# Causal 31-tap depthwise convolution rebuilt on even and odd phases (fast FIR), with a phase-split GLU buffer and new working areas

A Trainium2 kernel in raw Bass, reviewed for correctness before it was run.

## The reference

~~~python
import jax, jax.numpy as jnp
from jax import lax
import numpy as np
D_MODEL = 1024
BATCH = 1
SEQ = 2048
DEPTH = 1
CHUNK = 64
D_MIX = D_MODEL
HEAD_DIM = 64
D_ATTN = D_MIX // 2
N_Q_HEADS = D_ATTN // HEAD_DIM
N_KV_HEADS = 2
Q_PER_KV = N_Q_HEADS // N_KV_HEADS
WINDOW = 128
WINDOW_CHUNKS = WINDOW // CHUNK
ROPE_THETA = 500000.0
ROPE_DIM = HEAD_DIM // 4
D_CONV = D_MIX - D_ATTN
CONV_WIDTH = 31
D_FF = 2816
FFN_CONV_WIDTH = 3
LN_EPS = 1e-5
ALPHA = (2.0 * DEPTH) ** 0.25
BETA = (8.0 * DEPTH) ** -0.25
Q_END = N_Q_HEADS * HEAD_DIM
K_END = Q_END + N_KV_HEADS * HEAD_DIM
V_END = K_END + N_KV_HEADS * HEAD_DIM
D_IN = V_END + 2 * D_CONV
MAX_POS_OFFSET = 100000
kernel_name = "hymba_conformer_swa_sink_convffn_deepnorm"
def layer_norm(x, g, b):
    xf = x.astype(jnp.float32)
    mu = jnp.mean(xf, axis=-1, keepdims=True)
    var = jnp.mean(jnp.square(xf - mu), axis=-1, keepdims=True)
    y = (xf - mu) * lax.rsqrt(var + LN_EPS)
    return (y * g.astype(jnp.float32) + b.astype(jnp.float32)).astype(x.dtype)
def causal_depthwise_conv(x, w, b):
    k = w.shape[0]
    y = lax.conv_general_dilated(
        x, w[:, None, :].astype(x.dtype), window_strides=(1,), padding=[(k - 1, 0)],
        dimension_numbers=('NWC', 'WIO', 'NWC'), feature_group_count=x.shape[-1])
    return y + b.astype(x.dtype)
def partial_rotary(x, positions):
    half = ROPE_DIM // 2
    inv_freq = jnp.float32(ROPE_THETA) ** (-jnp.arange(half, dtype=jnp.float32) / half)
    ang = positions.astype(jnp.float32)[..., None] * inv_freq
    cos = jnp.cos(ang)[:, :, None, :]
    sin = jnp.sin(ang)[:, :, None, :]
    xr = x[..., :ROPE_DIM].astype(jnp.float32)
    x1, x2 = xr[..., :half], xr[..., half:]
    rot = jnp.concatenate([x1 * cos - x2 * sin, x2 * cos + x1 * sin], axis=-1).astype(x.dtype)
    return jnp.concatenate([rot, x[..., ROPE_DIM:]], axis=-1)
def swa_gqa_with_sinks(q, k, v, sinks):
    B, S = q.shape[0], q.shape[1]
    nc = S // CHUNK
    qc = q.reshape(B, nc, CHUNK, N_KV_HEADS, Q_PER_KV, HEAD_DIM)
    def band(t):
        tc = t.reshape(B, nc, CHUNK, N_KV_HEADS, HEAD_DIM)
        tp = jnp.pad(tc, ((0, 0), (WINDOW_CHUNKS - 1, 0), (0, 0), (0, 0), (0, 0)))
        return jnp.concatenate([tp[:, j:j + nc] for j in range(WINDOW_CHUNKS)], axis=2)
    kb, vb = band(k), band(v)
    scores = jnp.einsum('bcqhgd,bckhd->bchgqk', qc, kb,
                        preferred_element_type=jnp.float32) * (HEAD_DIM ** -0.5)
    key_chunk = (jnp.arange(nc)[:, None] - (WINDOW_CHUNKS - 1)
                 + jnp.arange(WINDOW)[None, :] // CHUNK)
    valid = (key_chunk >= 0)[None, :, None, None, None, :]
    scores = jnp.where(valid, scores, jnp.finfo(jnp.float32).min)
    sink = jnp.broadcast_to(
        sinks.astype(jnp.float32).reshape(N_KV_HEADS, Q_PER_KV)[None, None, :, :, None, None],
        scores.shape[:-1] + (1,))
    probs = jax.nn.softmax(jnp.concatenate([scores, sink], axis=-1), axis=-1)[..., :WINDOW]
    out = jnp.einsum('bchgqk,bckhd->bcqhgd', probs.astype(v.dtype), vb)
    return out.reshape(B, S, N_Q_HEADS * HEAD_DIM)
def conformer_conv(u, conv_w, conv_b, ln_g, ln_b):
    a, gate = jnp.split(u, 2, axis=-1)
    h = a * jax.nn.sigmoid(gate)
    h = causal_depthwise_conv(h, conv_w, conv_b)
    h = layer_norm(h, ln_g, ln_b)
    return jax.nn.silu(h)
def conv_gated_mlp(h, w_up, conv_w, conv_b, w_down):
    z = causal_depthwise_conv(h @ w_up, conv_w, conv_b)
    g, val = jnp.split(z, 2, axis=-1)
    return (jax.nn.gelu(g, approximate=False) * val) @ w_down
def setup_inputs(seed: int = 0) -> dict:
    key = jax.random.key(seed)
    ks = jax.random.split(key, 20)
    f32 = jnp.float32
    L = DEPTH
    def nrm(k, shape, scale):
        return jax.random.normal(k, shape, f32) * scale
    x = jax.random.normal(ks[0], (BATCH, SEQ, D_MODEL), f32)
    offsets = jax.random.randint(ks[1], (BATCH, 1), 0, MAX_POS_OFFSET, dtype=jnp.int32)
    positions = offsets + jnp.arange(SEQ, dtype=jnp.int32)[None, :]
    in_ln_g = 1.0 + nrm(ks[2], (D_MODEL,), 0.02)
    in_ln_b = nrm(ks[3], (D_MODEL,), 0.02)
    col_scale = jnp.concatenate([jnp.ones((K_END,), f32),
                                 jnp.full((V_END - K_END,), BETA, f32),
                                 jnp.ones((D_IN - V_END,), f32)])
    w_in = nrm(ks[4], (L, D_MODEL, D_IN), D_MODEL ** -0.5) * col_scale
    sinks = nrm(ks[5], (L, N_Q_HEADS), 0.5)
    conv_w = nrm(ks[6], (L, CONV_WIDTH, D_CONV), CONV_WIDTH ** -0.5)
    conv_b = nrm(ks[7], (L, D_CONV), 0.02)
    conv_ln_g = 1.0 + nrm(ks[8], (L, D_CONV), 0.02)
    conv_ln_b = nrm(ks[9], (L, D_CONV), 0.02)
    w_o = nrm(ks[10], (L, D_MIX, D_MODEL), BETA * D_MIX ** -0.5)
    ln1_g = 1.0 + nrm(ks[11], (L, D_MODEL), 0.02)
    ln1_b = nrm(ks[12], (L, D_MODEL), 0.02)
    w_up = nrm(ks[13], (L, D_MODEL, 2 * D_FF), D_MODEL ** -0.5)
    ffn_conv_w = nrm(ks[14], (L, FFN_CONV_WIDTH, 2 * D_FF), FFN_CONV_WIDTH ** -0.5)
    ffn_conv_b = nrm(ks[15], (L, 2 * D_FF), 0.02)
    w_down = nrm(ks[16], (L, D_FF, D_MODEL), BETA * D_FF ** -0.5)
    ln2_g = 1.0 + nrm(ks[17], (L, D_MODEL), 0.02)
    ln2_b = nrm(ks[18], (L, D_MODEL), 0.02)
    return {"x": x, "positions": positions, "in_ln_g": in_ln_g, "in_ln_b": in_ln_b,
            "w_in": w_in, "sinks": sinks, "conv_w": conv_w, "conv_b": conv_b,
            "conv_ln_g": conv_ln_g, "conv_ln_b": conv_ln_b, "w_o": w_o,
            "ln1_g": ln1_g, "ln1_b": ln1_b, "w_up": w_up, "ffn_conv_w": ffn_conv_w,
            "ffn_conv_b": ffn_conv_b, "w_down": w_down, "ln2_g": ln2_g, "ln2_b": ln2_b}
def reference(x, positions, in_ln_g, in_ln_b, w_in, sinks, conv_w, conv_b,
              conv_ln_g, conv_ln_b, w_o, ln1_g, ln1_b, w_up, ffn_conv_w,
              ffn_conv_b, w_down, ln2_g, ln2_b):
    B, S, _ = x.shape
    h = layer_norm(x, in_ln_g, in_ln_b)
    for l in range(DEPTH):
        proj = h @ w_in[l]
        q, k, v, u = jnp.split(proj, [Q_END, K_END, V_END], axis=-1)
        q = partial_rotary(q.reshape(B, S, N_Q_HEADS, HEAD_DIM), positions)
        k = partial_rotary(k.reshape(B, S, N_KV_HEADS, HEAD_DIM), positions)
        v = v.reshape(B, S, N_KV_HEADS, HEAD_DIM)
        attn = swa_gqa_with_sinks(q, k, v, sinks[l])
        conv = conformer_conv(u, conv_w[l], conv_b[l], conv_ln_g[l], conv_ln_b[l])
        mix = jnp.concatenate([attn, conv], axis=-1) @ w_o[l]
        h = layer_norm(ALPHA * h + mix, ln1_g[l], ln1_b[l])
        ffn = conv_gated_mlp(h, w_up[l], ffn_conv_w[l], ffn_conv_b[l], w_down[l])
        h = layer_norm(ALPHA * h + ffn, ln2_g[l], ln2_b[l])
    return h
_drawn_inputs = setup_inputs
def setup_inputs(seed=0):
    import zlib
    import numpy as np
    out = dict(_drawn_inputs(seed))
    spreads = {}
    factors = {'in_ln_b': 2.818,
     'sinks': 64.0,
     'conv_b': 6.649,
     'conv_ln_g': 8.0,
     'conv_ln_b': 21.428,
     'ln1_g': 2.698,
     'ln1_b': 2.759,
     'ffn_conv_b': 6.421,
     'ln2_g': 8.2,
     'ln2_b': 8.342}
    for name, (base, spread) in spreads.items():
        noise = np.random.default_rng([zlib.crc32(name.encode()), seed]).standard_normal(out[name].shape)
        drawn = base * np.exp(spread * noise) if base else spread * noise
        out[name] = __import__('jax').numpy.asarray(drawn.astype(out[name].dtype))
    for name, factor in factors.items():
        out[name] = (out[name] * factor).astype(out[name].dtype)
    return out
~~~

## The kernel before

This version passed the check below.

Parts that the change does not touch are left out, as marked.

~~~python
from contextlib import ExitStack
import numpy as np
import concourse.bass as bass
from concourse import mybir
F32 = mybir.dt.float32
F32R = mybir.dt.float32r
I32 = mybir.dt.int32
ALU = mybir.AluOpType
ACT = mybir.ActivationFunctionType
AX = mybir.AxisListType
P = 128
SEQ = 2048
D = 1024
HEAD = 64
CHUNK = 64
NQ, NKV = 8, 2
QKV = (NQ + 2 * NKV) * HEAD
DC = 512
TAPS = 31
HALO = TAPS - 1
ACT_TAPS = 9
DFF = 2816
FTAPS = 3
EPS = 1e-5
ROT = HEAD // 4
ROPE_THETA = 500000.0
ALPHA = 2.0 ** 0.25
KT = D // P
NT = SEQ // P
BLK = 512
NB = SEQ // BLK
RB = BLK // P
CT = DC // P
QT = QKV // P
FT = DFF // P
HALF = FT // 2
STREAM = [("a", 0), ("gate", 0)]
# ... lines 38 to 40 left out
IN_TILES = [{"a": QT, "gate": QT + CT, "qkv": 0}[_kind] + _j for _kind, _j in STREAM]
PAR_TAPS = 0
PAR_CB = PAR_TAPS + CT * TAPS
PAR_LNG = PAR_CB + CT
PAR_LNB = PAR_LNG + CT
PAR_FTAPS = PAR_LNB + CT
PAR_FB = PAR_FTAPS + 2 * FT * FTAPS
PAR_SINK = PAR_FB + 2 * FT
PAR_N = PAR_SINK + NKV * 4
CON_ID, CON_ROT, CON_ONES, CON_FREQ = 0, P, 2 * P, 3 * P
CON_N = 3 * P + 4
TWO_PI = 2 * np.pi
# ... lines 53 to 55 left out
ROUND = 1.5 * 2.0 ** 23
BELOW_PI = 3.1415925
class Count:
    def __init__(self, sem, eng):
        self.sem, self.eng, self.base, self.n = sem, eng, 0, 0
    def inc(self, ins):
        ins.then_inc(self.sem, 1)
        self.n += 1
        return self.n
    def wait(self, n=None):
        self.eng.wait_ge(self.sem, self.base + (self.n if n is None else n))
def row_to_all(ap):
    return ap.rearrange("(o n) -> o n", o=1).broadcast_to([P, ap.shape[0]])
def refine_rstd(nc, chain, rstd, v, y, t):
    chain.wait()
    chain.inc(nc.vector.tensor_tensor(t, y, y, ALU.mult))
    chain.wait()
    chain.inc(nc.vector.scalar_tensor_tensor(out=t, in0=t, scalar=-0.5, in1=v, op0=ALU.mult, op1=ALU.mult))
    chain.wait()
    chain.inc(nc.vector.scalar_tensor_tensor(out=rstd, in0=t, scalar=1.5, in1=y, op0=ALU.add, op1=ALU.mult))
def phase_project(nc, x, positions, ln_g, ln_b, w_tiles, par, con, h_scr, qkv_scr, conv_scr, trig_scr):
    ctx = ExitStack()
    with ctx:
        def sb(name, shape, dt=F32):
            return ctx.enter_context(nc.sbuf_tensor(name, shape, dt))
        used = []
        def sem(name):
            used.append(ctx.enter_context(nc.semaphore(name)))
            return used[-1]
        hT_hi = sb("a_hT_hi", [P, KT, SEQ], F32R)
        hT_lo = sb("a_hT_lo", [P, KT, SEQ], F32R)
        w_raw = sb("a_w_raw", [P, 2, KT, P])
        w_hi = sb("a_w_hi", [P, 2, KT, P], F32R)
        w_lo = sb("a_w_lo", [P, 2, KT, P], F32R)
        glu = sb("a_glu", [P, 2, HALO + SEQ])
        sig = sb("a_sig", [P, BLK])
        q_out = sb("a_q_out", [P, 2, BLK])
        spare = sb("a_spare", [P, D])
        xs = sb("a_xs", [P, RB, D])
        hs = [glu[:, 1, 0:D], glu[:, 1, D:2 * D], q_out[:, :, :].rearrange("p s t -> p (s t)"), spare[:]]
        prod = spare[:].rearrange("p (s t) -> p s t", s=2)
        conv_out = xs[:, :, :].rearrange("p (s a) d -> p s (a d)", s=2)
        gb = sb("a_gb", [P, 2, D])
        g_bc, b_bc = gb[:, 0, :], gb[:, 1, :]
        part = gb[:, :, :].rearrange("p s t -> p (s t)")
        ident = sb("a_ident", [P, P])
        taps = sb("a_taps", [P, CT, TAPS])
        cbias = sb("a_cbias", [P, CT])
        stat = sb("a_stat", [P, RB, 2, 6])
        mv = sb("a_mv", [P, RB, 2])
        vs = sb("a_vs", [P, 5, RB])
        veps, root, inv, tmp, rstd = (vs[:, k, :] for k in range(5))
        nmr = sb("a_nmr", [P, RB])
        ang, turns, freq = sb("a_ang", [P, P]), sb("a_turns", [P, P]), sb("a_freq", [P, 4])
        trig = sb("a_trig", [P, 3, P])
        pos = sb("a_pos", [P, P], I32)
        half_pi = sb("a_half_pi", [P, 1])
        mm = [ctx.enter_context(nc.psum_tensor(f"a_mm{k}", [P, BLK], F32)) for k in range(4)]
        acc = ctx.enter_context(nc.psum_tensor("a_acc", [P, SEQ], F32))
# ... lines 115 to 121 left out
        tp_ok, tp_free, hi_ok, lo_ok = sem("a_tp"), sem("a_tp_free"), sem("a_hi"), sem("a_lo")
        whi_ok, wlo_ok = sem("a_whi"), sem("a_wlo")
        mm_ok, mm_free = sem("a_mm"), sem("a_mm_free")
        pad_ok, glu_ok = sem("a_pad"), sem("a_glu")
        conv_ok, conv_free, dve_seq = sem("a_conv"), sem("a_conv_free"), sem("a_dve")
        stats_seen, prod_ok, part_ok = sem("a_stats_seen"), sem("a_prod"), sem("a_part")
        q_st = [sem(f"a_q_st{s}") for s in range(2)]
        c_st = [sem(f"a_c_st{s}") for s in range(2)]
        pos_ld, ang_seq, ang_ok, trig_ok, trig_st = (sem("a_" + n) for n in ("pos_ld", "ang_seq", "ang", "trig", "trig_st"))
        half_pi_ok = sem("a_half_pi_ok")
        block = ctx.enter_context(nc.Block())
        def tap_of(j, k):
            return taps[:, bass.ds(j, 1), k:k + 1].rearrange("p o t -> p (o t)")
        @block.sync
        def _(sp):
            sp.dma_start(ident[:], con[:, CON_ID:CON_ID + P]).then_inc(con_ld, 16)
            for r in range(RB):
                sp.dma_start(xs[:, r, :], x[bass.ts(r, P), :]).then_inc(x_ld[r], 16)
            sp.dma_start(g_bc, row_to_all(ln_g)).then_inc(par_ld, 16)
            sp.dma_start(b_bc, row_to_all(ln_b)).then_inc(par_ld, 16)
            sp.dma_start(taps[:], par[:, PAR_TAPS:PAR_TAPS + CT * TAPS].rearrange("p (c t) -> p c t", c=CT)).then_inc(par_ld, 16)
            sp.dma_start(cbias[:], par[:, PAR_CB:PAR_CB + CT]).then_inc(par_ld, 16)
            for s in range(2):
                sp.dma_start(w_raw[:, s, :, :], w_tiles[s, :, :, :]).then_inc(w_ld[s], 16)
            def reload(n, r):
                sp.wait_ge(norm_ok, RB * n + (r + 1))
                sp.dma_start(xs[:, r, :], x[bass.ds((n * RB + (RB + r)) * P, P), :]).then_inc(x_ld[r], 16)
            def store(n, r):
                sp.wait_ge(h_ok, RB * n + (r + 1))
                sp.dma_start(h_scr[bass.ds(RB * n + r, 1), :, :].rearrange("o p d -> p (o d)"), hs[r]).then_inc(h_st[r], 16)
            with sp.Fori(0, NB - 1) as n:
                reload(n, 0)
# ... lines 154 to 159 left out
            with sp.Fori(0, CT - 1) as j:
                for u in range(4):
                    sp.wait_ge(wlo_ok, 4 * j + (u + 1))
                    sp.dma_start(w_raw[:, u % 2, :, :], w_tiles[bass.ds(4 * j + (u + 2), 1), :, :, :].rearrange("o p k c -> p (o k) c")).then_inc(w_ld[u % 2], 16)
            for r in range(RB):
                sp.wait_ge(h_st[r], 16 * NB)
        @block.scalar
        def _(act):
            def weights_hi(nth, slot):
                act.wait_ge(w_ld[slot], nth * 16)
                nc.scalar.copy(w_hi[:, slot, :, :], w_raw[:, slot, :, :]).then_inc(whi_ok, 1)
            def block_root(n):
                act.wait_ge(veps_ok, n + 1)
                nc.scalar.activation(root, veps, ACT.Sqrt).then_inc(root_ok, 1)
            def norm(n, r):
                act.wait_ge(nmr_ok, n + 1)
                if not (isinstance(n, int) and n == 0):
                    act.wait_ge(h_st[r], n * 16)
                nc.scalar.activation(hs[r], xs[:, r, :], ACT.Identity, bias=nmr[:, r:r + 1],
                                     scale=rstd[:, r:r + 1]).then_inc(norm_ok, 1)
            def hi_of(n, r):
                act.wait_ge(tp_ok, RB * n + (r + 1))
                nc.scalar.copy(hT_hi[:, :, bass.ds((RB * n + r) * P, P)], tp[r % 2]).then_inc(hi_ok, 1)
            def take_a(e, slot, col, bank):
                act.wait_ge(mm_ok, e + 1)
                nc.scalar.copy(glu[:, slot, bass.ds(col, BLK)], mm[bank][:]).then_inc(mm_free, 1)
            def take_gate(e, k, bank):
                act.wait_ge(mm_ok, e + 1)
                act.wait_ge(glu_ok, k + 1)
                nc.scalar.activation(sig[:], mm[bank][:], ACT.Sigmoid).then_inc(mm_free, 1)
            nc.scalar.preload_act_table(ACT.Sqrt)
            act.sem_inc(mm_free, 2)
            act.sem_inc(conv_ok, 1)
            act.sem_inc(q_st[0], 16)
            act.sem_inc(q_st[1], 16)
            block_root(0)
            for r in range(RB):
                norm(0, r)
            weights_hi(1, 0)
            weights_hi(1, 1)
            def block(n, first, last):
                hi_of(n, 0)
                hi_of(n, 1)
                if not first:
                    take_a(2 * n - 2, 0, n * BLK + (HALO - BLK), 2)
                if not last:
                    block_root(n + 1)
                hi_of(n, 2)
                if not last:
                    norm(n + 1, 0)
                hi_of(n, 3)
                if not last:
                    for r in range(1, RB):
                        norm(n + 1, r)
                if not first:
                    take_gate(2 * n - 1, n - 1, 3)
            block(0, True, False)
            for f in range(ROT // 2):
                act.dma_start(pos[f * NT:(f + 1) * NT, :], positions.rearrange("o (t q) -> (o t) q", t=NT)).then_inc(pos_ld, 16)
            act.dma_start(freq[:], con[:, CON_FREQ:CON_FREQ + 4]).then_inc(pos_ld, 16)
            with act.Fori(1, NB - 1) as n:
                block(n, False, False)
            block(NB - 1, False, True)
            take_a(2 * NB - 2, 0, (NB - 1) * BLK + HALO, 2)
            weights_hi(2, 0)
            take_gate(2 * NB - 1, NB - 1, 3)
            weights_hi(2, 1)
            act.wait_ge(half_pi_ok, 1)
            act.wait_ge(ang_ok, 2)
            nc.scalar.activation(trig[:, 0, :], turns[:], ACT.Sin, bias=half_pi[:], scale=-1.0).then_inc(trig_ok, 1)
            nc.scalar.activation(trig[:, 1, :], ang[:], ACT.Sin).then_inc(trig_ok, 1)
            nc.scalar.activation(trig[:, 2, :], ang[:], ACT.Sin, scale=-1.0).then_inc(trig_ok, 1)
            act.wait_ge(trig_ok, 3)
            act.dma_start(trig_scr.rearrange("c f (t q) -> (f t) c q", t=NT), trig[:, :, :]).then_inc(trig_st, 16)
            for r in range(RB):
                act.wait_ge(h_st[r], 16 * NB)
            act.sem_inc(conv_free, 32)
            def tap_products(j, at):
                for i in range(at * ACT_TAPS // 2, (at + 1) * ACT_TAPS // 2):
                    k, c = divmod(i, NB)
                    if i == 0:
                        act.wait_ge(glu_ok, NB * j + (NB + 1))
                        act.wait_ge(conv_ok, j + 1)
                    if k:
                        act.wait_ge(part_ok, (ACT_TAPS - 1) * NB * j + (i - NB + 1))
                    dst = prod[:, i % 2, :] if k else part[:, c * BLK:(c + 1) * BLK]
                    nc.scalar.activation(dst, glu[:, j % 2, bass.ds(c * BLK + k, BLK)], ACT.Copy, scale=tap_of(j, k)).then_inc(prod_ok, 1)
            def store_q(e, k):
                act.wait_ge(mm_free, e + 3)
                act.dma_start(qkv_scr[k // NB, :, bass.ts(k % NB, BLK)], q_out[:, k % 2, :]).then_inc(q_st[k % 2], 16)
            def take_qkv(i, j):
                for n in range(NB):
                    e, k = NB * i + n, NB * j + n
                    act.wait_ge(mm_ok, e + 1)
                    act.wait_ge(q_st[k % 2], 16 * (k // 2 + 1))
                    nc.scalar.copy(q_out[:, k % 2, :], mm[n][:]).then_inc(mm_free, 1)
                    if n:
                        store_q(e - 1, k - 1)
# ... lines 258 to 260 left out
            def store_conv(j):
                act.wait_ge(conv_ok, j + 2)
                act.wait_ge(conv_free, 16 * (j + 2))
                act.dma_start(conv_scr[j, :, :], conv_out[:, j % 2, :]).then_inc(conv_free, 16)
            def last_tap_products(at):
                if at < 2 * NB:
                    tap_products(CT - 1, at)
            for i, (kind, j) in enumerate(STREAM[2:], 2):
                for n in range(NB):
                    if kind == "a":
                        if n == 0:
                            act.wait_ge(conv_ok, j)
                        take_a(NB * i + n, j % 2, n * BLK + HALO, n)
                        tap_products(j - 1, n)
                    elif kind == "gate":
                        take_gate(NB * i + n, NB * j + n, n)
                        tap_products(j - 1, NB + n)
                if kind == "qkv":
                    take_qkv(i, j)
                if i + 2 < len(STREAM):
                    weights_hi(i // 2 + 2, i % 2)
                if kind == "qkv" and j < CT - 1:
                    store_conv(j)
            store_conv(CT - 1)
            act.wait_ge(conv_free, 16 * (CT + 2))
            for s in range(2):
                act.wait_ge(q_st[s], 16 * (QT * NB // 2 + 1))
            act.wait_ge(trig_st, 16)
        @block.gpsimd
        def _(pool):
            nc.gpsimd.memset(half_pi[:], float(np.pi / 2)).then_inc(half_pi_ok, 1)
            nc.gpsimd.memset(glu[:, 0, 0:HALO], 0.0).then_inc(glu_ok, 1)
            def weights_lo(s, slot):
                pool.wait_ge(whi_ok, s + 1)
                nc.gpsimd.tensor_tensor(w_lo[:, slot, :, :], w_raw[:, slot, :, :], w_hi[:, slot, :, :].bitcast(F32),
                                        ALU.subtract).then_inc(wlo_ok, 1)
            def add_bias(n, r):
                pool.wait_ge(scaled_ok, RB * n + (r + 1))
                nc.gpsimd.tensor_tensor(hs[r], hs[r], b_bc, ALU.add).then_inc(h_ok, 1)
            def gate(e, slot, col):
                pool.wait_ge(mm_free, e + 3)
                v = glu[:, slot, bass.ds(col, BLK)]
                nc.gpsimd.tensor_tensor(v, v, sig[:], ALU.mult).then_inc(glu_ok, 1)
            pool.sem_inc(part_ok, 2)
            pool.wait_ge(par_ld, 64)
            for r in range(RB):
                add_bias(0, r)
            weights_lo(0, 0)
            weights_lo(1, 1)
            add_bias(1, 0)
            add_bias(1, 1)
            with pool.Fori(1, NB - 1) as n:
                add_bias(n, 2)
                add_bias(n, 3)
                add_bias(n + 1, 0)
                add_bias(n + 1, 1)
                gate(2 * n - 1, 0, n * BLK + (HALO - BLK))
            add_bias(NB - 1, 2)
            add_bias(NB - 1, 3)
            gate(2 * NB - 3, 0, (NB - 2) * BLK + HALO)
            weights_lo(2, 0)
            gate(2 * NB - 1, 0, (NB - 1) * BLK + HALO)
            weights_lo(3, 1)
            pool.wait_ge(h_st[0], 16 * NB)
            pool.wait_ge(tp_ok, NT)
            nc.gpsimd.memset(glu[:, 1, 0:HALO], 0.0).then_inc(pad_ok, 1)
            def tap_sums(j, at):
                for i in range(at * ACT_TAPS // 2, (at + 1) * ACT_TAPS // 2):
                    k, c = divmod(i, NB)
                    if k == 0:
                        continue
                    pool.wait_ge(prod_ok, ACT_TAPS * NB * j + (i + 1))
                    if k > 1:
                        pool.wait_ge(part_ok, (ACT_TAPS - 1) * NB * j + (i - 2 * NB + 3))
                    p = part[:, c * BLK:(c + 1) * BLK]
                    nc.gpsimd.tensor_tensor(p, p, prod[:, i % 2, :], ALU.add).then_inc(part_ok, 1)
            for i, (kind, j) in enumerate(STREAM[2:], 2):
                for n in range(NB):
                    if kind == "a":
                        tap_sums(j - 1, n)
                    elif kind == "gate":
                        gate(NB * i + n, j % 2, n * BLK + HALO)
                        tap_sums(j - 1, NB + n)
                    elif 0 <= j - (CT - 1) < 2:
                        tap_sums(CT - 1, NB * (j - (CT - 1)) + n)
                if i + 2 < len(STREAM):
                    weights_lo(i + 2, i % 2)
        @block.vector
        def _(dve):
            chain = Count(dve_seq, dve)
            STEPS = 2 * RB + RB + 4
# ... lines 352 to 356 left out
            def block_stats(n):
                chain.wait()
                dve.sem_inc(stats_seen, 1)
                for r in range(RB):
                    chain.inc(nc.vector.bn_aggr(mv[:, r, :], stat[:, r, :, :].rearrange("p a s -> p (a s)")))
                chain.wait()
                nc.vector.tensor_scalar(veps, mv[:, :, 1], EPS, None, ALU.add).then_inc(veps_ok, 1)
                dve.wait_ge(root_ok, n + 1)
                chain.inc(nc.vector.reciprocal(inv, root))
                dve.wait_ge(veps_ok, n + 1)
                refine_rstd(nc, chain, rstd, veps, inv, tmp)
                chain.wait()
                nc.vector.scalar_tensor_tensor(out=nmr[:], in0=mv[:, :, 0], scalar=-1.0, in1=rstd, op0=ALU.mult,
                                               op1=ALU.mult).then_inc(nmr_ok, 1)
                assert chain.n == STEPS
            def scale(n, r):
                dve.wait_ge(norm_ok, RB * n + (r + 1))
                nc.vector.tensor_tensor(hs[r], hs[r], g_bc, ALU.mult).then_inc(scaled_ok, 1)
            def lo_of(n, r):
                dve.wait_ge(hi_ok, RB * n + (r + 1))
# ... lines 377 to 407 left out
            seq.inc(nc.vector.tensor_copy(ang[:], pos[:]))
            seq.wait()
            seq.inc(nc.vector.tensor_scalar(ang[:], ang[:], freq[:, 0:1], None, ALU.mult))
            seq.wait()
            seq.inc(nc.vector.tensor_scalar(turns[:], ang[:], 1 / TWO_PI, ROUND, ALU.mult, ALU.add))
            seq.wait()
            seq.inc(nc.vector.tensor_scalar(turns[:], turns[:], ROUND, None, ALU.subtract))
            for pi_k in (PI_1, PI_2, PI_3):
                seq.wait()
                seq.inc(nc.vector.scalar_tensor_tensor(out=ang[:], in0=turns[:], scalar=-pi_k, in1=ang[:], op0=ALU.mult, op1=ALU.add))
            seq.wait()
            nc.vector.tensor_scalar(ang[:], ang[:], BELOW_PI, -BELOW_PI, ALU.min, ALU.max).then_inc(ang_ok, 1)
            dve.wait_ge(ang_ok, 1)
            nc.vector.scalar_tensor_tensor(out=turns[:], in0=ang[:], scalar=-1.0, in1=ang[:], op0=ALU.mult, op1=ALU.max).then_inc(ang_ok, 1)
            dve.wait_ge(pad_ok, 1)
            with dve.Fori(0, CT) as j:
                dve.wait_ge(glu_ok, NB * j + (NB + 1))
                chain.base, chain.n = j * (TAPS - ACT_TAPS) + NB * STEPS, 0
                dve.wait_ge(conv_ok, j + 1)
                for k in range(ACT_TAPS, TAPS):
                    src = glu[:, bass.ds(j % 2, 1), k:k + SEQ].rearrange("p o t -> p (o t)")
                    if k == ACT_TAPS:
                        v = nc.vector.tensor_scalar(acc[:], src, tap_of(j, k), cbias[:, bass.ds(j, 1)], ALU.mult, ALU.add)
                    else:
                        chain.wait()
                        v = nc.vector.scalar_tensor_tensor(out=acc[:], in0=src, scalar=tap_of(j, k), in1=acc[:],
                                                           op0=ALU.mult, op1=ALU.add)
                    chain.inc(v)
                chain.wait()
                dve.wait_ge(part_ok, (ACT_TAPS - 1) * NB * (j + 1) + 2)
                dve.wait_ge(conv_free, 16 * (j + 1))
                nc.vector.tensor_tensor(conv_out[:, bass.ds(j % 2, 1), :].rearrange("p o t -> p (o t)"), acc[:], part,
                                        ALU.add).then_inc(conv_ok, 1)
        @block.tensor
        def _(pe):
            def transposes(n, r):
                pe.wait_ge(h_ok, RB * n + (r + 1))
                for k in range(KT):
                    last = nc.tensor.transpose(tp[r % 2][:, k, :], hs[r][:, bass.ts(k, P)], ident[:])
                last.then_inc(tp_ok, 1)
            def products(slot, ks, rhs_at, bank, done):
                for k in ks:
                    for w, h in ((w_hi, hT_hi), (w_hi, hT_lo), (w_lo, hT_hi)):
# ... lines 451 to 455 left out
            def sweep(n, m, half):
                if half == 0:
                    pe.wait_ge(mm_free, 2 * n + (m + 1))
                products(m, range(half * KT // 2, (half + 1) * KT // 2), bass.ds(n * BLK, BLK), 2 + m, half == 1)
            pe.wait_ge(con_ld, 16)
# ... lines 461 to 475 left out
            with pe.Fori(0, CT - 1) as j:
                for u in range(4):
                    pe.wait_ge(wlo_ok, 4 * j + (u + 3))
                    for n in range(NB):
                        pe.wait_ge(mm_free, 4 * NB * j + (2 * NB + NB * u + n - 1))
                        products(u % 2, range(KT), bass.ts(n, BLK), n, True)
        ctx.pop_all().close()
# ... lines 483 to 490 left out
def after(eng, sem, value):
    if not isinstance(value, int) or value > 0:
        eng.wait_ge(sem, value)
def each(ap, n):
    return ap.unsqueeze(1).broadcast_to([P, n, ap.shape[1]])
def along(ap, n):
    return ap.unsqueeze(2).broadcast_to([P, ap.shape[1], n])
MASKED = -3.0e38
SCALE = HEAD ** -0.5
CHUNKS = P // CHUNK
GROUPS = 4
KEYS = 2 * CHUNK
WO_SLOTS = 8
EARLY = BLK
P1, P5, P6, P4, P7, P2, P3 = range(7)
SPAN = SEQ // 2
HK = KT // 2
Q1, Q6, Q7, Q5, Q2, Q4, Q3 = range(7)
STEADY = (Q1, Q6, Q7, Q5, Q2, Q4, Q3)
AGAIN = (Q1, Q6, Q7, Q5, Q3, Q2, Q4)
BANK = {Q1: 0, Q2: 0, Q6: 1, Q7: 2, Q4: 2, Q5: 3, Q3: 3}
POS = {Q1: 0, Q7: 1, Q6: 2, Q5: 3, Q2: 4, Q4: 5, Q3: 6}
HI_PART, LO_PART = range(2)
FRESH = (Q1, Q6, Q7, Q5)
FORMS = (STEADY, (Q1, Q6, Q7, Q5, Q3, Q2, Q4))
# ... lines 516 to 527 left out
def phase_rest(nc, trig_scr, par, con, w_o, ln1_g, ln1_b, h_scr, qkv_scr, conv_scr, h1T_scr, w_tiles, act_scr, w_down, ln_g, ln_b, h1_scr, out):
    ctx, mix, up = ExitStack(), ExitStack(), ExitStack()
    with ctx:
        def sb(name, shape, dt=F32, home=up):
            return home.enter_context(nc.sbuf_tensor(name, shape, dt))
        def ps(name, shape, home=up):
            return home.enter_context(nc.psum_tensor(name, shape, F32))
        def sem(name):
            return ctx.enter_context(nc.semaphore(name))
        def msb(name, shape, dt=F32):
            return mix.enter_context(nc.sbuf_tensor(name, shape, dt))
        def mps(name, shape):
            return mix.enter_context(nc.psum_tensor(name, shape, F32))
# ... lines 541 to 605 left out
        PAD = FTAPS - 1
# ... lines 607 to 637 left out
        RAW = 5
        PAIRS = NT // 2
        UNITS = 7 * PAIRS
        BANKS = 4
# ... lines 642 to 666 left out
        LO, HI = 0, 1
        FIRST, SECOND = slice(0, BLK), slice(BLK, D)
# ... lines 669 to 673 left out
        PIECES = {P1: [(0, 0)], P5: [(0, 1)], P6: [(1, 1)], P4: [(1, 0)], P7: [(1, 1), (0, 1)], P2: [(1, 0)], P3: [(1, 1)]}
        FIRST_PIECE = [HALF * (ph + (ph > P7)) for ph in range(7)]
        def piece(ph, k, which=0):
            return FIRST_PIECE[ph] + len(PIECES[ph]) * k + which
        OWNER = [HALF * ph + k for ph in range(7) for k in range(HALF) for _ in PIECES[ph]]
        SHARE = ((0, 1), (2, 3), (4, 5), (6, 7), (8,), (9,), (10,), ())
        LN_ORDER = [(HI, i) for i in range(PAIRS)] + [(LO, i) for i in range(PAIRS)]
# ... lines 681 to 718 left out
        EARLY_SUMS = [(P5, k) for k in SHARE[0]]
        def rows_hi(act, u):
            act.wait_ge(a_ld[u % 2], 16 * (u // 2 + 1))
            if u > 1:
                act.wait_ge(y_ok, u - 1)
            nc.scalar.copy(a_hi[:, u % 2, :, :], a_raw[:, u % 2, :, :]).then_inc(ahi_ok, 1)
        def piece_hi(act, ph, k):
            q = piece(ph, k)
# ... lines 727 to 732 left out
            elif ph == 1:
                act.wait_ge(mm_ok, 7 * 2 * FT)
            nc.scalar.copy(wd[:, ph % 2, k, HI_PART, :], wd_raw[:, q % RAW, :]).then_inc(dwhi_ok, 1)
        def rows_lo(dve, u):
            dve.wait_ge(ahi_ok, u + 1)
# ... lines 738 to 748 left out
        def right_of(p, s):
            if p == 0:
                return spare if s in (Q2, Q4) else stage[:, {Q1: 0, Q3: 0, Q5: 1, Q6: 2}[s], :, :]
            return stage[:, {Q1: 0, Q7: 0, Q3: 0, Q5: 1, Q2: 1, Q4: 1, Q6: 2}[s], :, :]
        def form(s, part):
            return forms[:, POS[s], part, :, :]
        def made(st, s):
# ... lines 756 to 762 left out
        def load_trig(eng, cols, pads, landed):
            for dst, pad, planes in ((cos, pads[0], (0, 0)), (sin, pads[1], (2, 1))):
                eng.wait_ge(*pad)
                for g in range(NKV):
                    for k in range(2):
                        at = HEAD * g + rot_half * k
                        eng.dma_start(dst[at:at + rot_half, cols], trig_scr[planes[k], :, cols]).then_inc(landed, 16)
        def load_turned(eng, x, g):
            row = HEAD * g
            heads = q_rows[4 * HEAD * g:4 * HEAD * (g + 1), x.tokens()].rearrange("(h d) t -> d h t", d=HEAD)
            for to, of in ((0, rot_half), (rot_half, 0)):
                eng.dma_start(turned[row + to:row + to + rot_half, x.slot, 0:4, :], heads[of:of + rot_half]).then_inc(turned_ld[x.slot], 16)
                eng.dma_start(turned[row + to:row + to + rot_half, x.slot, 4, :], qkv_scr[4, row + of:row + of + rot_half, x.tokens()]).then_inc(turned_ld[x.slot], 16)
        def bodies(eng, body, last=1):
            def at(t):
# ... lines 778 to 788 left out
        def _(sp):
            def load_w(j):
                src = w_tiles[bass.ds(2 * j, 2), :, :, :].rearrange("m p k c -> p m (k c)")
                sp.dma_start(w_raw[:, :, :, :].rearrange("p m k c -> p m (k c)"), src).then_inc(w_ld, 16)
            def load_b(dst, p, k, n, landed):
                at = slice(SPAN * p + BLK * n, SPAN * p + BLK * (n + 1))
                sp.dma_start(dst, h1T_scr[HK * k:HK * (k + 1), :, at].rearrange("k p t -> p k t")).then_inc(landed, 16)
            def to(ph, st):
                return act_scr[ph, bass.ds(st.e, 1), :, BLK * st.p:BLK * (st.p + 1)].rearrange("o p t -> p (o t)")
            def store(st):
                sp.wait_ge(act_ok, st.i + 1)
                if st.odd:
                    sp.dma_start(to(P2, st), odd[:, 0:BLK]).then_inc(odd_st, 16)
                    sp.dma_start(to(P4, st), odd[:, BLK:]).then_inc(odd_st, 16)
                    sp.wait_ge(s1_ok, st.pair + 1)
                    sp.dma_start(to(P5, st), s1[:]).then_inc(s1_st, 16)
                    sp.wait_ge(s2_ok, st.pair + 1)
                    sp.dma_start(to(P6, st), s2[:]).then_inc(s2_st, 16)
                    sp.wait_ge(s4_ok, st.pair + 1)
                    sp.dma_start(to(P3, st), s34[:]).then_inc(s4_st, 16)
                else:
                    sp.dma_start(to(P1, st), even[:, 0:BLK]).then_inc(even_st, 16)
                    sp.wait_ge(s3_ok, st.pair + 1)
                    sp.dma_start(to(P7, st), s34[:]).then_inc(s3_st, 16)
            def refill(st, j):
                sp.wait_ge(wlo_ok, split(st, Q3))
# ... lines 815 to 826 left out
            def load_vc(x):
                if isinstance(x.t, int) and x.t == 0:
                    v, at, n = v_in[:, 0, CHUNK:], 0, P
                else:
                    v, at, n = v_in[:, x.slot, :], x.t * P - CHUNK, P + CHUNK
                sp.dma_start(v, qkv_scr[5, :, bass.ds(at, n)]).then_inc(vc_ld[x.slot], 16)
                sp.dma_start(conv_in[:, x.slot, :, :], conv_scr[:, :, x.tokens()].rearrange("c p t -> p c t")).then_inc(vc_ld[x.slot], 16)
            def load_h(x):
                sp.dma_start(h_in[:, x.slot, :], h_scr[bass.ds(x.t, 1), :, :].rearrange("o p d -> p (o d)")).then_inc(h_ld[x.slot], 16)
            def rotated(x):
                sp.wait_ge(qr_ok, x.t + 1)
                sp.wait_ge(sin_qk_ok, 2 * x.t + 2)
                sp.wait_ge(kr_ok, x.t + 1)
            def store_row(q):
                sp.wait_ge(h1_ok, q.t + 1)
                sp.dma_start(h1_scr[bass.ds(q.t, 1), :, :].rearrange("o p d -> p (o d)"), r[:, q.slot, :]).then_inc(h1_st[q.slot], 16)
            def store_turned(q):
                sp.wait_ge(h1T_ok, q.t + 2)
# ... lines 845 to 848 left out
            for dst, at, n in ((ident, CON_ID, P), (ones, CON_ONES, P)):
                sp.dma_start(dst[:], con[:, at:at + n]).then_inc(con_ld, 16)
            for dst, at in ((cg[:], PAR_LNG), (cb[:], PAR_LNB)):
                sp.dma_start(dst, par[:, at:at + CT]).then_inc(con_ld, 16)
            sp.dma_start(sink[:, :, :], par[:, PAR_SINK:PAR_N].rearrange("p (g a) -> p g a", g=NKV)).then_inc(con_ld, 16)
            sp.wait_ge(turned_pad, 2)
# ... lines 855 to 887 left out
            for t in range(NT - 7, NT - 1):
# ... lines 889 to 896 left out
                if t == NT - 5:
                    sp.dma_start(taps[:, :, :], par[:, PAR_FTAPS:PAR_FB].rearrange("p (c t) -> p c t", t=FTAPS)).then_inc(con_ld, 16)
                    sp.dma_start(bias[:], par[:, PAR_FB:PAR_SINK]).then_inc(con_ld, 16)
                if t == NT - 4:
# ... lines 901 to 958 left out
        def _(pool):
# ... lines 960 to 972 left out
            def gated_sums(st):
                pool.wait_ge(act_ok, st.i + 1)
                lo, hi = slice(0, BLK), slice(BLK, SPAN)
                if not st.odd:
                    pool.wait_ge(s4_st, 16 * st.pair + 16)
                    nc.gpsimd.tensor_tensor(s34[:], even[:, lo], even[:, hi], ALU.subtract).then_inc(s3_ok, 1)
                    return
                after(pool, s1_st, 16 * st.pair)
                nc.gpsimd.tensor_tensor(s1[:], even[:, hi], odd[:, hi], ALU.add).then_inc(s1_ok, 1)
                pool.wait_ge(s1_ok, st.pair + 1)
                after(pool, s2_st, 16 * st.pair)
                nc.gpsimd.tensor_tensor(s2[:], s1[:], even[:, lo], ALU.subtract).then_inc(s2_ok, 1)
                pool.wait_ge(s2_ok, st.pair + 1)
                pool.wait_ge(s3_st, 16 * st.pair + 16)
# ... lines 987 to 1000 left out
            def cosines(m):
# ... lines 1002 to 1004 left out
                nc.gpsimd.tensor_tensor(qk_cos[:, :, :], qk_in[:, m.slot, :, :], each(cos[:, m.tokens()], 5), ALU.mult).then_inc(cos_ok, 1)
            def first_difference(part):
                half = slice(2 * part, 2 * part + 2)
                pool.wait_ge(b11_ld, 16)
# ... lines 1009 to 1113 left out
        def _(act):
            def weights_hi(st, s):
# ... lines 1116 to 1119 left out
                else:
                    act.wait_ge(w_ld, 16 * st.i + 16)
                nc.scalar.copy(w_hi[:, s, :, :], left_of(s)).then_inc(whi_ok, 1)
            def right_hi(p, s):
                landed = {Q1: (b11_ld, 1 + p), Q2: (b21_ld, 1 + p), Q3: (b22_ld, 2 + 2 * p)}
# ... lines 1125 to 1130 left out
                if p == 0 and s == Q7:
                    nc.scalar.copy(form(s, HI_PART).rearrange("p (m k) t -> p m k t", m=2), early).then_inc(rhi_ok, 1)
                    return
                nc.scalar.copy(form(s, HI_PART), right_of(p, s)).then_inc(rhi_ok, 1)
            def keep_p1(st):
                act.wait_ge(mm_ok, made(st, Q1))
                after(act, c12_ok, st.i)
                after(act, c21_ok, st.i)
                nc.scalar.copy(u2[:], mm[0][:]).then_inc(p1_ok, 1)
            def take_c11(st):
                act.wait_ge(mm_ok, made(st, Q2))
                after(act, convg_ok, st.i)
                nc.scalar.copy(z[:, 0, PAD:PAD + BLK], mm[0][:]).then_inc(c11_ok, 1)
            def tap_last(st, m):
                s = bass.ds(2 * st.j + m, 1)
                nc.scalar.activation(y[:, m, :], z[:, m, PAD:], ACT.Identity, bias=bias[:, s],
                                     scale=taps[:, s, PAD:PAD + 1].rearrange("p o t -> p (o t)")).then_inc(tapv_ok if m else tapg_ok, 1)
            def tap_v(st):
                act.wait_ge(c22_ok, st.i + 1)
# ... lines 1150 to 1244 left out
            def wo_hi_of(ks):
                for k in ks:
                    act.wait_ge(wo_ld[k // 2], 32)
                    nc.scalar.copy(wo_hi[:, k, :], wo_raw[:, k % WO_SLOTS, :]).then_inc(wo_hi_ok, 1)
            def attn_hi(c):
                act.wait_ge(pv_ps, c.t + 1)
# ... lines 1251 to 2119 left out
def build(nc, io, out):
    def scratch(name, shape):
        return nc.dram_tensor(name, shape, F32, kind="Internal").ap()
# ... lines 2123 to 2129 left out
def lay_out(v):
# ... lines 2131 to 2140 left out
    sinks = np.tile(pairs[:, None], (1, CHUNKS, 1, 1)).reshape(NKV * GROUPS, P).T
# ... lines 2142 to 2162 left out
def kernel(**inputs):
# ... lines 2164 to 2167 left out
    io = {k: nc.dram_tensor(k, v.shape, mybir.dt.from_np(v.dtype), kind="ExternalInput").ap() for k, v in arrays.items()}
    out = nc.dram_tensor("out", (1, SEQ, D), F32, kind="ExternalOutput").ap()
# ... lines 2170 to 2173 left out
~~~

## The change

The 31-tap convolution in `phase_project` becomes a two-phase fast FIR. The gated activations are stored as even and odd samples, and three half-length filters replace the full-length one: even taps on the even phase, odd taps on the odd phase, and summed taps on the sum of the phases. The Vector engine runs the even and mixed filters as two interleaved chains in PSUM. ScalarE and GpSimd build the odd-tap filter in `part`, and the two output phases are recombined into `conv_out`. The aim is to cut the Vector engine's work per channel tile from 22 full-length taps to 32 half-length ones.

~~~diff
--- before.py
+++ after.py
@@ -17,9 +17,14 @@
 QKV = (NQ + 2 * NKV) * HEAD
 DC = 512
 TAPS = 31
 HALO = TAPS - 1
-ACT_TAPS = 9
+LEAD = HALO // 2
+ETAPS, OTAPS = LEAD + 1, LEAD
+FOLD = SEQ // 2
+REACH = LEAD + FOLD
+PIECES = ((0, FOLD // 2), (FOLD // 2, FOLD // 2 + 1))
+NP = len(PIECES)
 DFF = 2816
 FTAPS = 3
 EPS = 1e-5
 ROT = HEAD // 4
@@ -86,22 +91,23 @@
         hT_lo = sb("a_hT_lo", [P, KT, SEQ], F32R)
         w_raw = sb("a_w_raw", [P, 2, KT, P])
         w_hi = sb("a_w_hi", [P, 2, KT, P], F32R)
         w_lo = sb("a_w_lo", [P, 2, KT, P], F32R)
-        glu = sb("a_glu", [P, 2, HALO + SEQ])
-        sig = sb("a_sig", [P, BLK])
+        glu = sb("a_glu", [P, 2, 2, REACH + 1])
+        sig = sb("a_sig", [P, 2, BLK // 2])
         q_out = sb("a_q_out", [P, 2, BLK])
-        spare = sb("a_spare", [P, D])
+        spare = sb("a_spare", [P, D + 2])
         xs = sb("a_xs", [P, RB, D])
-        hs = [glu[:, 1, 0:D], glu[:, 1, D:2 * D], q_out[:, :, :].rearrange("p s t -> p (s t)"), spare[:]]
-        prod = spare[:].rearrange("p (s t) -> p s t", s=2)
+        hs = [glu[:, 1, 0, 0:D], glu[:, 1, 1, 0:D], q_out[:, :, :].rearrange("p s t -> p (s t)"), spare[:, 0:D]]
+        prod = spare[:, :].rearrange("p (s t) -> p s t", s=2)
         conv_out = xs[:, :, :].rearrange("p (s a) d -> p s (a d)", s=2)
-        gb = sb("a_gb", [P, 2, D])
-        g_bc, b_bc = gb[:, 0, :], gb[:, 1, :]
-        part = gb[:, :, :].rearrange("p s t -> p (s t)")
+        gb = sb("a_gb", [P, 2 * (REACH + 1)])
+        g_bc, b_bc = gb[:, 0:D], gb[:, D:2 * D]
+        part, both = gb[:, 0:FOLD + 1], gb[:, REACH + 1:REACH + 1 + REACH]
         ident = sb("a_ident", [P, P])
         taps = sb("a_taps", [P, CT, TAPS])
         cbias = sb("a_cbias", [P, CT])
+        ctaps, cbias2 = sb("a_ctaps", [P, CT, ETAPS]), sb("a_cbias2", [P, CT])
         stat = sb("a_stat", [P, RB, 2, 6])
         mv = sb("a_mv", [P, RB, 2])
         vs = sb("a_vs", [P, 5, RB])
         veps, root, inv, tmp, rstd = (vs[:, k, :] for k in range(5))
@@ -127,12 +133,16 @@
         stats_seen, prod_ok, part_ok = sem("a_stats_seen"), sem("a_prod"), sem("a_part")
         q_st = [sem(f"a_q_st{s}") for s in range(2)]
         c_st = [sem(f"a_c_st{s}") for s in range(2)]
         pos_ld, ang_seq, ang_ok, trig_ok, trig_st = (sem("a_" + n) for n in ("pos_ld", "ang_seq", "ang", "trig", "trig_st"))
-        half_pi_ok = sem("a_half_pi_ok")
+        half_pi_ok, ctaps_ok = sem("a_half_pi_ok"), sem("a_ctaps_ok")
         block = ctx.enter_context(nc.Block())
         def tap_of(j, k):
             return taps[:, bass.ds(j, 1), k:k + 1].rearrange("p o t -> p (o t)")
+        def phases(slot, n):
+            return glu[:, slot, :, bass.ds(n * (BLK // 2) + LEAD, BLK // 2)]
+        def by_phase(bank):
+            return mm[bank][:].rearrange("p (m f) -> p f m", f=2)
         @block.sync
         def _(sp):
             sp.dma_start(ident[:], con[:, CON_ID:CON_ID + P]).then_inc(con_ld, 16)
             for r in range(RB):
@@ -179,15 +189,15 @@
                                      scale=rstd[:, r:r + 1]).then_inc(norm_ok, 1)
             def hi_of(n, r):
                 act.wait_ge(tp_ok, RB * n + (r + 1))
                 nc.scalar.copy(hT_hi[:, :, bass.ds((RB * n + r) * P, P)], tp[r % 2]).then_inc(hi_ok, 1)
-            def take_a(e, slot, col, bank):
+            def take_a(e, slot, n, bank):
                 act.wait_ge(mm_ok, e + 1)
-                nc.scalar.copy(glu[:, slot, bass.ds(col, BLK)], mm[bank][:]).then_inc(mm_free, 1)
+                nc.scalar.copy(phases(slot, n), by_phase(bank)).then_inc(mm_free, 1)
             def take_gate(e, k, bank):
                 act.wait_ge(mm_ok, e + 1)
                 act.wait_ge(glu_ok, k + 1)
-                nc.scalar.activation(sig[:], mm[bank][:], ACT.Sigmoid).then_inc(mm_free, 1)
+                nc.scalar.activation(sig[:, :, :], by_phase(bank), ACT.Sigmoid).then_inc(mm_free, 1)
             nc.scalar.preload_act_table(ACT.Sqrt)
             act.sem_inc(mm_free, 2)
             act.sem_inc(conv_ok, 1)
             act.sem_inc(q_st[0], 16)
@@ -200,9 +210,9 @@
             def block(n, first, last):
                 hi_of(n, 0)
                 hi_of(n, 1)
                 if not first:
-                    take_a(2 * n - 2, 0, n * BLK + (HALO - BLK), 2)
+                    take_a(2 * n - 2, 0, n - 1, 2)
                 if not last:
                     block_root(n + 1)
                 hi_of(n, 2)
                 if not last:
@@ -219,9 +229,9 @@
             act.dma_start(freq[:], con[:, CON_FREQ:CON_FREQ + 4]).then_inc(pos_ld, 16)
             with act.Fori(1, NB - 1) as n:
                 block(n, False, False)
             block(NB - 1, False, True)
-            take_a(2 * NB - 2, 0, (NB - 1) * BLK + HALO, 2)
+            take_a(2 * NB - 2, 0, NB - 1, 2)
             weights_hi(2, 0)
             take_gate(2 * NB - 1, NB - 1, 3)
             weights_hi(2, 1)
             act.wait_ge(half_pi_ok, 1)
@@ -234,17 +244,19 @@
             for r in range(RB):
                 act.wait_ge(h_st[r], 16 * NB)
             act.sem_inc(conv_free, 32)
             def tap_products(j, at):
-                for i in range(at * ACT_TAPS // 2, (at + 1) * ACT_TAPS // 2):
-                    k, c = divmod(i, NB)
+                for i in range(at * OTAPS * NP // 8, (at + 1) * OTAPS * NP // 8):
+                    k, c = divmod(i, NP)
+                    first, size = PIECES[c]
                     if i == 0:
                         act.wait_ge(glu_ok, NB * j + (NB + 1))
                         act.wait_ge(conv_ok, j + 1)
                     if k:
-                        act.wait_ge(part_ok, (ACT_TAPS - 1) * NB * j + (i - NB + 1))
-                    dst = prod[:, i % 2, :] if k else part[:, c * BLK:(c + 1) * BLK]
-                    nc.scalar.activation(dst, glu[:, j % 2, bass.ds(c * BLK + k, BLK)], ACT.Copy, scale=tap_of(j, k)).then_inc(prod_ok, 1)
+                        act.wait_ge(part_ok, (OTAPS - 1) * NP * j + (i - NP + 1))
+                    dst = prod[:, i % 2, 0:size] if k else part[:, first:first + size]
+                    src = glu[:, j % 2, 1, first + k:first + k + size]
+                    nc.scalar.activation(dst, src, ACT.Copy, scale=tap_of(j, 2 * k + 1)).then_inc(prod_ok, 1)
             def store_q(e, k):
                 act.wait_ge(mm_free, e + 3)
                 act.dma_start(qkv_scr[k // NB, :, bass.ts(k % NB, BLK)], q_out[:, k % 2, :]).then_inc(q_st[k % 2], 16)
             def take_qkv(i, j):
@@ -269,9 +281,9 @@
                 for n in range(NB):
                     if kind == "a":
                         if n == 0:
                             act.wait_ge(conv_ok, j)
-                        take_a(NB * i + n, j % 2, n * BLK + HALO, n)
+                        take_a(NB * i + n, j % 2, n, n)
                         tap_products(j - 1, n)
                     elif kind == "gate":
                         take_gate(NB * i + n, NB * j + n, n)
                         tap_products(j - 1, NB + n)
@@ -288,20 +300,20 @@
             act.wait_ge(trig_st, 16)
         @block.gpsimd
         def _(pool):
             nc.gpsimd.memset(half_pi[:], float(np.pi / 2)).then_inc(half_pi_ok, 1)
-            nc.gpsimd.memset(glu[:, 0, 0:HALO], 0.0).then_inc(glu_ok, 1)
+            nc.gpsimd.memset(glu[:, 0, :, 0:LEAD], 0.0).then_inc(glu_ok, 1)
             def weights_lo(s, slot):
                 pool.wait_ge(whi_ok, s + 1)
                 nc.gpsimd.tensor_tensor(w_lo[:, slot, :, :], w_raw[:, slot, :, :], w_hi[:, slot, :, :].bitcast(F32),
                                         ALU.subtract).then_inc(wlo_ok, 1)
             def add_bias(n, r):
                 pool.wait_ge(scaled_ok, RB * n + (r + 1))
                 nc.gpsimd.tensor_tensor(hs[r], hs[r], b_bc, ALU.add).then_inc(h_ok, 1)
-            def gate(e, slot, col):
+            def gate(e, slot, n):
                 pool.wait_ge(mm_free, e + 3)
-                v = glu[:, slot, bass.ds(col, BLK)]
-                nc.gpsimd.tensor_tensor(v, v, sig[:], ALU.mult).then_inc(glu_ok, 1)
+                v = phases(slot, n)
+                nc.gpsimd.tensor_tensor(v, v, sig[:, :, :], ALU.mult).then_inc(glu_ok, 1)
             pool.sem_inc(part_ok, 2)
             pool.wait_ge(par_ld, 64)
             for r in range(RB):
                 add_bias(0, r)
@@ -313,34 +325,35 @@
                 add_bias(n, 2)
                 add_bias(n, 3)
                 add_bias(n + 1, 0)
                 add_bias(n + 1, 1)
-                gate(2 * n - 1, 0, n * BLK + (HALO - BLK))
+                gate(2 * n - 1, 0, n - 1)
             add_bias(NB - 1, 2)
             add_bias(NB - 1, 3)
-            gate(2 * NB - 3, 0, (NB - 2) * BLK + HALO)
+            gate(2 * NB - 3, 0, NB - 2)
             weights_lo(2, 0)
-            gate(2 * NB - 1, 0, (NB - 1) * BLK + HALO)
+            gate(2 * NB - 1, 0, NB - 1)
             weights_lo(3, 1)
             pool.wait_ge(h_st[0], 16 * NB)
             pool.wait_ge(tp_ok, NT)
-            nc.gpsimd.memset(glu[:, 1, 0:HALO], 0.0).then_inc(pad_ok, 1)
+            nc.gpsimd.memset(glu[:, 1, :, 0:LEAD], 0.0).then_inc(pad_ok, 1)
             def tap_sums(j, at):
-                for i in range(at * ACT_TAPS // 2, (at + 1) * ACT_TAPS // 2):
-                    k, c = divmod(i, NB)
+                for i in range(at * OTAPS * NP // 8, (at + 1) * OTAPS * NP // 8):
+                    k, c = divmod(i, NP)
+                    first, size = PIECES[c]
                     if k == 0:
                         continue
-                    pool.wait_ge(prod_ok, ACT_TAPS * NB * j + (i + 1))
+                    pool.wait_ge(prod_ok, OTAPS * NP * j + (i + 1))
                     if k > 1:
-                        pool.wait_ge(part_ok, (ACT_TAPS - 1) * NB * j + (i - 2 * NB + 3))
-                    p = part[:, c * BLK:(c + 1) * BLK]
-                    nc.gpsimd.tensor_tensor(p, p, prod[:, i % 2, :], ALU.add).then_inc(part_ok, 1)
+                        pool.wait_ge(part_ok, (OTAPS - 1) * NP * j + (i - 2 * NP + 3))
+                    p = part[:, first:first + size]
+                    nc.gpsimd.tensor_tensor(p, p, prod[:, i % 2, 0:size], ALU.add).then_inc(part_ok, 1)
             for i, (kind, j) in enumerate(STREAM[2:], 2):
                 for n in range(NB):
                     if kind == "a":
                         tap_sums(j - 1, n)
                     elif kind == "gate":
-                        gate(NB * i + n, j % 2, n * BLK + HALO)
+                        gate(NB * i + n, j % 2, n)
                         tap_sums(j - 1, NB + n)
                     elif 0 <= j - (CT - 1) < 2:
                         tap_sums(CT - 1, NB * (j - (CT - 1)) + n)
                 if i + 2 < len(STREAM):
@@ -418,27 +431,45 @@
             seq.wait()
             nc.vector.tensor_scalar(ang[:], ang[:], BELOW_PI, -BELOW_PI, ALU.min, ALU.max).then_inc(ang_ok, 1)
             dve.wait_ge(ang_ok, 1)
             nc.vector.scalar_tensor_tensor(out=turns[:], in0=ang[:], scalar=-1.0, in1=ang[:], op0=ALU.mult, op1=ALU.max).then_inc(ang_ok, 1)
+            nc.vector.tensor_copy(ctaps[:, :, 0], taps[:, :, 0]).then_inc(ctaps_ok, 1)
+            nc.vector.tensor_tensor(ctaps[:, :, 1:], taps[:, :, 2::2], taps[:, :, 1:HALO:2], ALU.add).then_inc(ctaps_ok, 1)
+            nc.vector.tensor_scalar(cbias2[:], cbias[:], 2.0, None, ALU.mult).then_inc(ctaps_ok, 1)
+            even, mixed = acc[:, 0:FOLD], acc[:, FOLD:]
             dve.wait_ge(pad_ok, 1)
+            dve.wait_ge(ctaps_ok, 3)
             with dve.Fori(0, CT) as j:
+                def flat(ap):
+                    return ap.rearrange("p o t -> p (o t)")
+                def phase(f, at, n):
+                    return glu[:, bass.ds(j % 2, 1), f, at:at + n].rearrange("p o t -> p (o t)")
+                OPS = 1 + 2 * ETAPS + 2
+                chain.base, chain.n = j * OPS + NB * STEPS, 0
                 dve.wait_ge(glu_ok, NB * j + (NB + 1))
-                chain.base, chain.n = j * (TAPS - ACT_TAPS) + NB * STEPS, 0
                 dve.wait_ge(conv_ok, j + 1)
-                for k in range(ACT_TAPS, TAPS):
-                    src = glu[:, bass.ds(j % 2, 1), k:k + SEQ].rearrange("p o t -> p (o t)")
-                    if k == ACT_TAPS:
-                        v = nc.vector.tensor_scalar(acc[:], src, tap_of(j, k), cbias[:, bass.ds(j, 1)], ALU.mult, ALU.add)
-                    else:
-                        chain.wait()
-                        v = nc.vector.scalar_tensor_tensor(out=acc[:], in0=src, scalar=tap_of(j, k), in1=acc[:],
-                                                           op0=ALU.mult, op1=ALU.add)
-                    chain.inc(v)
+                chain.inc(nc.vector.tensor_tensor(both, phase(0, 0, REACH), phase(1, 0, REACH), ALU.add))
+                chain.inc(nc.vector.tensor_scalar(even, phase(0, 0, FOLD), tap_of(j, 0), cbias[:, bass.ds(j, 1)], ALU.mult, ALU.add))
+                chain.wait(1)
+                chain.inc(nc.vector.tensor_scalar(mixed, both[:, 0:FOLD], flat(ctaps[:, bass.ds(j, 1), 0:1]), cbias2[:, bass.ds(j, 1)],
+                                                  ALU.mult, ALU.add))
+                for k in range(1, ETAPS):
+                    chain.wait(chain.n - 1)
+                    chain.inc(nc.vector.scalar_tensor_tensor(out=even, in0=phase(0, k, FOLD), scalar=tap_of(j, 2 * k), in1=even,
+                                                             op0=ALU.mult, op1=ALU.add))
+                    chain.wait(chain.n - 1)
+                    chain.inc(nc.vector.scalar_tensor_tensor(out=mixed, in0=both[:, k:k + FOLD], scalar=flat(ctaps[:, bass.ds(j, 1), k:k + 1]),
+                                                             in1=mixed, op0=ALU.mult, op1=ALU.add))
+                to = conv_out[:, bass.ds(j % 2, 1), :].rearrange("p o (m f) -> p f (o m)", f=2)
+                dve.wait_ge(part_ok, (OTAPS - 1) * NP * (j + 1) + 2)
+                dve.wait_ge(conv_free, 16 * (j + 1))
+                chain.wait(chain.n - 1)
+                chain.inc(nc.vector.tensor_tensor(to[:, 0, :], even, part[:, 0:FOLD], ALU.add))
+                chain.wait(chain.n - 1)
+                chain.inc(nc.vector.tensor_tensor(to[:, 1, :], mixed, part[:, 1:], ALU.subtract))
                 chain.wait()
-                dve.wait_ge(part_ok, (ACT_TAPS - 1) * NB * (j + 1) + 2)
-                dve.wait_ge(conv_free, 16 * (j + 1))
-                nc.vector.tensor_tensor(conv_out[:, bass.ds(j % 2, 1), :].rearrange("p o t -> p (o t)"), acc[:], part,
-                                        ALU.add).then_inc(conv_ok, 1)
+                assert chain.n == OPS
+                nc.vector.tensor_tensor(to[:, 1, :], to[:, 1, :], even, ALU.subtract).then_inc(conv_ok, 1)
         @block.tensor
         def _(pe):
             def transposes(n, r):
                 pe.wait_ge(h_ok, RB * n + (r + 1))
~~~

## The check

The check is the build for the chip, then a run in the instruction-level simulator with its race detector on. The run must end, and the outputs must be finite and agree with the reference within bounds. The ways it can end:

A. it passes
B. a data race: two accesses to the same memory (SBUF, PSUM or DRAM) that nothing orders, a PSUM bank conflict among them
C. a semaphore race: a wait that different increments can meet, or an increment or clear that is not ordered with a wait and can change what the wait sees
D. deadlock or hang: instructions wait on each other for ever, whether the build finds the cycle, the simulator stops, or the run times out
E. NaN or inf turns up in an output or on the way
F. wrong values: finite, but they differ from the reference by more than the check allows
G. a read of memory that was never written or still holds another tile's data, or an access out of bounds
H. the build refuses the kernel: no space, an operand or instruction that the hardware rules do not allow, or a check of the builder such as low-precision accumulation
I. the chip stops the program with an error

## The review, before the run

**Algebra: safe.** Write E[m]=g[2m], O[m]=g[2m+1], with A the even taps on E (16) and B the odd taps on O (15). `ctaps[0]=w0` and `ctaps[k]=w[2k]+w[2k-1]`. The mixed filter then gives A[m] + y[2m+1] + B[m+1]. The code subtracts `part[:, 1:]` and `even`, which is right. Bias is 2cb − cb = cb. The extra fp32 cancellation is small.

**Indices: safe.**
- REACH is 1039. `both[:, k:k+FOLD]` and `phase(0, k, FOLD)` end at 15+1024 = 1039.
- The last ScalarE source slice ends at 512+14+513 = 1039. Column 1039 is never written and never read.
- Both strided tap slices hold 15 entries.

**Vector chain: safe.** OPS = 1+32+2 = 35, and the assert agrees. The even op for tap k has count 2+2k and the mixed op 3+2k. `chain.wait(chain.n - 1)` therefore always covers the previous op of the same chain. The last subtraction follows a full `chain.wait()`. No op takes two PSUM inputs.

**`part_ok` and `prod_ok`: safe.**
- Pool makes 28 sums per tile, and DVE waits for `28*(j+1)+2`.
- After sum i the count is 28j+i+1. Product i reuses a slot freed by sum i−2, which needs 28j+i−1, exactly the wait. The Pool wait for k>1 gives the same number.
- The eight `at` slices cover 0..30 on both engines, so no cycle arises.

**`gb` reuse: safe.** `both` overwrites `b_bc` only after `pad_ok`. Pool raises that after `tp_ok >= NT`, which implies every `h_ok`. `part` is first written after ScalarE has waited on every `h_st[r]`.

**Space: tight, seems to fit.** The visible tensors add up to about 211.9 kB per partition against about 208 KiB. The change adds about 0.4 kB.

**`glu` slot 1 pad: least trust.** Slot 1 doubles as layer-norm staging. Formerly `hs[0]` and `hs[1]` were columns 0:D and D:2D of one row. The 30-column pad then lay entirely in `hs[0]`, and `pool.wait_ge(h_st[0], 16 * NB)` was sufficient.

Now `hs[1] = glu[:, 1, 1, 0:D]`, and the pad is `nc.gpsimd.memset(glu[:, 1, :, 0:LEAD], 0.0)`. It clears columns 0:15 of both phases, so it overwrites the start of `hs[1]` too. The wait is still `h_st[0]` alone, plus `tp_ok >= NT`.

`tp_ok` covers the PE reads. It does not cover the SP store DMA of `hs[1]` to `h_scr` in block NB−1, whose only completion signal is `h_st[1]` reaching 64.

Looking for another path to that completion:
- ScalarE `norm(3, 1)` waits only for `h_st[1] >= 48`, the third store.
- ScalarE waits for 64 on every row only after the trig work. The last ScalarE signal Pool needs before the memset is `whi_ok >= 4`, from `weights_hi(2, 1)`, which comes earlier in ScalarE's program.
- SP's own waits on `h_st[r]` stand after its weight loads and signal nobody.
- The weight loads SP issues after its stores do reach Pool through `w_ld` and `whi_ok`. However, the Trainium skill's DMA page says completion is not FIFO per issuing engine, so a later load proves nothing about an earlier store. The kernel's one-semaphore-per-slot style (`h_st[r]`, `q_st[s]`) agrees.

So a Pool write and a DMA read of the same 15 columns of `hs[1]` are unordered. In time the store has probably finished, so values would likely be right, but a detector working from ordering should report it. Waiting on `h_st[1]` as well would close it.

**Other slot 1 writers: safe.** `take_a` for j=1 follows ScalarE's waits on all four `h_st`.

Chances: A 13%, B 76%, C 2%, D 2%, E 1%, F 2%, G 1%, H 3%, I 0%.

Forecast: B

## The result

The version passed the check. It also gave the right result on a Trainium2 chip.

## Which parts matter

Each of these was run through the same check:

- the change without its part at lines 292 to 322 (from `nc.gpsimd.memset(glu[:, 0, 0:HALO], 0.0).then_inc(glu_ok, 1)`) of the kernel before: was refused by the build ("IndexError: slice (Some(0), Some(30), None) for dimension 2 is out of range [0, 2] for [128, 2, 2, 1040] /   line 2201, in kernel: build(nc, io, out) /   line 2158, in build: phase_project(nc, io["x"], io["positions"], io["in_ln_g"], io["in_ln_b"], io["w_in"], io["par"], io["con"], h, qkv, conv, trig)")

## Why

**The pad of `glu` slot 1 is the place where the order is least plain.** The new `nc.gpsimd.memset(glu[:, 1, :, 0:LEAD], 0.0)` writes columns 0:15 of both phases. It therefore touches `hs[1] = glu[:, 1, 1, 0:D]` as well as `hs[0]`. Ahead of it Pool waits for `h_st[0]` and `tp_ok`, and never for `h_st[1]`. The other party is the last SP store of `hs[1]`, which reads those columns.

A chain does run from that store to the memset:

- SP's weight loop, `sp.dma_start(w_raw[:, u % 2, :, :], ...)`, stands after every `store` call. The calls must lie in lines 154 to 159, which are left out above, because SP's code after the weight loop only waits.
- With j=0, u=1 the loop issues the second load of slot 1, which brings `w_ld[1]` to 32.
- `weights_hi(2, 1)` on ScalarE waits for that 32, and its copy is the fourth increment of `whi_ok`.
- Pool's `weights_lo(3, 1)` waits for `whi_ok >= 4` and stands before the memset.

The weak link is the first, which no semaphore carries: store and load follow each other on SP's queue. The Trainium skill's "DMA: Bandwidth & Descriptors" says that on one queue of one SDMA engine, a completed later descriptor means an earlier one has finished reading. It also makes k the largest divisor up to 16 of both slowest dimensions. Both DMAs have 128 partitions outermost, so both use all 16 engines. A full count on the load then means the store has read `hs[1]` on every engine, and a finished read is all the memset needs.

This would explain the pass, but no run shows that the detector used this path. Whether moving `weights_lo(3, 1)` below the memset would bring out a race is not run.

**Vector chains.** For tap k the even op has count 2+2k and the mixed op 3+2k, so `chain.wait(chain.n - 1)` always covers the previous op on the same half of `acc`. `OPS` is 1+32+2 = 35, which the assert confirms and `chain.base` uses. Without the assert, a wrong `OPS` would shift the waits of every later trip.

**`part` and `prod`.** Pool adds 14·2 = 28 per tile to `part_ok`, and DVE waits for `28*(j+1) + 2`. DVE raises `conv_ok` on the last subtraction of a tile, after a `chain.wait()` that covers both reads of `part`. ScalarE's next tile waits on `conv_ok` before it rewrites `part`. With the increment on the addition into `to[:, 0, :]`, `part` could be overwritten while still being read.

**Sizes.** `part` needs 1025 columns because the odd outputs subtract `part[:, 1:]`. Hence the second piece has 513 columns and `spare` has `D + 2`. The last ScalarE source slice ends at 512+14+513 = 1039, so it reads up to column 1038, the last column written. One more column would read column 1039, which nothing writes.

**`gb`.** `both` occupies columns 1040 to 2078, over part of `b_bc`. DVE writes it after `pad_ok`, which follows every `add_bias` in Pool's program.

**Recombination.** The mixed filter gives A[m] + y[2m+1] + B[m+1] with bias 2cb. Subtracting `part[:, 1:]` and `even` leaves y[2m+1] with bias cb.

The run without the Pool part was refused because `0:HALO` now falls on the two-entry phase dimension. It shows that this part belongs to the layout and says nothing about ordering.

## On a chip

The right result on the chip fits the ordering but does not prove it, since a store that merely finishes early would look the same. The order of the memset behind the last store of `hs[1]` rests on the rule in the Trainium skill's "DMA: Bandwidth & Descriptors" about finished reads on one queue of one engine, and on store and load both using all 16 engines. No semaphore in the printed code carries that link.

## The review in hindsight

The review found the right place and even the right path: it wrote that the weight loads issued after the stores "do reach Pool through `w_ld` and `whi_ok`". It then dropped that path with "completion is not FIFO per issuing engine, so a later load proves nothing about an earlier store."

That step stretched a narrower rule. The rule's example is a later DMA on one engine behind an earlier one on 16, and here both transfers have 128 partitions, so both use 16. The review did not work out k for either.

It also did not use what the store does to the contested bytes. The store reads `hs[1]`. The same page says that, on one queue of one SDMA engine, a completed later descriptor guarantees that an earlier one has finished reading, though not writing. The hazard was a write after a read, so the weaker guarantee was enough. The shapes `w_raw[:, u % 2, :, :]` and `hs[r]`, and the position of SP's weight loop, gave this before any run.

The checks of the algebra, indices, chain counts, `part_ok` and `gb` fit the pass. The remark that waiting on `h_st[1]` would close the place remains fair as hardening.

## What to carry to other kernels

When a staging buffer is re-sliced, list again which slices each later write touches and compare them with the waits written for the old slices. If a semaphore looks missing, follow the waits the engine has already passed, including later DMAs on the same queue. For such a link, ask whether the earlier DMA reads or writes the contested bytes and how many SDMA engines each transfer uses: the rule speaks of reads on one queue of one engine, and says nothing of engines that the later DMA did not use. The order to write into a kernel is a wait on the earlier DMA's own completion semaphore.
